# A change to a kernel

A Trainium2 kernel in raw Bass. Each change is traced through the code before it is run; then its result is given, and at the end why.

## The inputs

From the reference program:

~~~python
D_MODEL = 1024
BATCH = 1
SEQ = 256
DEPTH = 2
N_HEADS = 8
HEAD_DIM = 64
ATTN_WIDTH = N_HEADS * HEAD_DIM
CONV_WIDTH = 512
CONV_K = 31
DILATED_GROUPS = ((128, 1), (512, 4), (2048, 16))
BLK = 128
ROPE_THETA = 10000.0
N_EXPERT_GROUPS = 4
EXPERTS_PER_GROUP = 8
N_EXPERTS = N_EXPERT_GROUPS * EXPERTS_PER_GROUP
EXPERT_FF = 512
TOP_K_IN_GROUP = 2
MOE_BLOCK = 128
PLE_DIM = 256
EPS = 1e-6
NEG_INF = -1e30
W_IN_SPLITS = (ATTN_WIDTH, 2 * ATTN_WIDTH, 3 * ATTN_WIDTH,
               3 * ATTN_WIDTH + CONV_WIDTH, 3 * ATTN_WIDTH + 2 * CONV_WIDTH,
               3 * ATTN_WIDTH + 2 * CONV_WIDTH + D_MODEL)
W_IN_COLS = 3 * ATTN_WIDTH + 2 * CONV_WIDTH + 2 * D_MODEL
DEPTH_2 = 1
D_RNN = 1344
LRU_BLOCKS = 4
LRU_BLOCK_W = D_RNN // LRU_BLOCKS
CONV_W = 4
LRU_C = 8.0
N_HEADS_2 = 16
N_KV_GROUPS = 4
HEADS_PER_GROUP = N_HEADS_2 // N_KV_GROUPS
CMP_BLOCK = 32
CMP_STRIDE = 16
SEL_BLOCK = 64
N_SELECT = 16
WINDOW = 512
PHI_HIDDEN = 256
Q_BLOCK = 32
SEL_FORCED = 1e4
def setup_inputs(seed=0):
    out = dict(first_inputs(seed))
    for name, value in second_inputs(seed + 1).items():
        if name != "x":
            out[name + "_2"] = value
    return out
def setup_inputs(seed=0):
    import zlib
    import numpy as np
    out = dict(_drawn_inputs(seed))
    spreads = {}
    factors = {'b_route_group': 2.852,
     'gate_a_b_2': 8.0,
     'gate_x_b_2': 4.384,
     'phi_k_pe_2': 8.0,
     'phi_v_pe_2': 3.797,
     'q_norm_2': 8.0,
     'kc_norm_2': 8.0,
     'ks_norm_2': 8.0,
     'kw_norm_2': 8.0}
    for name, (base, spread) in spreads.items():
        noise = np.random.default_rng([zlib.crc32(name.encode()), seed]).standard_normal(out[name].shape)
        drawn = base * np.exp(spread * noise) if base else spread * noise
        out[name] = __import__('jax').numpy.asarray(drawn.astype(out[name].dtype))
    for name, factor in factors.items():
        out[name] = (out[name] * factor).astype(out[name].dtype)
    return out
~~~

## The kernel

This version passes the check below. Parts that the changes do not touch are left out, as marked.

~~~python
from contextlib import ExitStack
import concourse.bass as bass
import numpy as np
from concourse import mybir
F32 = mybir.dt.float32
U32 = mybir.dt.uint32
ALU = mybir.AluOpType
ACT = mybir.ActivationFunctionType
AX_X = mybir.AxisListType.X
P = 128
T = 256
TT = T // P
D = 1024
DC = D // P
BANK = 512
# ... lines 16 to 18 left out
DEPTH = 2
# ... lines 20 to 25 left out
GROUPS, PER_GROUP, FF = 4, 8, 512
EXPERTS = GROUPS * PER_GROUP
FC = FF // P
SLOTS = 32
QUAD = P // SLOTS
QUADS = EXPERTS // QUAD
QUAD_SLABS = DC + FC
PLE = 256
ROUTES = GROUPS + EXPERTS
DILATED = ((128, 1), (512, 4), (2048, 16))
# ... lines 36 to 56 left out
C_ID, C_MASK, C_COS, C_SIN, C_HEAD, C_IOTA, C_SEEN = 0, 128, 512, 768, 1024, 1152, 1160
# ... lines 58 to 62 left out
def constants():
    c = np.zeros((P, C_COLS), np.float32)
    c[:, C_ID:C_ID + P] = np.eye(P)
    for n, off in enumerate((0, P, 0)):
        d = off + np.arange(P)[:, None] - np.arange(P)[None, :]
        count = sum(((d >= 0) & (d % dil == 0) & (d <= win)).astype(np.float32) for win, dil in DILATED)
# ... lines 69 to 147 left out
RING, EXTRA = 6, 3
SLAB = 4096
class Slabs:
    def __init__(self):
        self.slot, self.before, self.nth, self.shape, self.name = [], [], [], [], []
        self.last = {s: None for s in range(RING + EXTRA)}
        self.count = {s: 0 for s in range(RING + EXTRA)}
        self.first = {}
# ... lines 156 to 166 left out
    def until(self, consumed):
        n = 0
        while n < len(self.slot) and (self.before[n] is None or self.before[n] <= consumed):
            n += 1
        return n
def plan():
    s = Slabs()
    ring, second = range(RING), range(3)
    for l in range(DEPTH):
# ... lines 176 to 180 left out
        for _ in range(2):
            s.add((l, "w_out"), ring, P, DC, BANK)
        m0 = len(s.slot)
# ... lines 184 to 192 left out
        for _ in range(2):
            s.add((l, "ple_gate"), tail, P, DC, BANK)
    for n in ("u_rnn", "u_gate"):
        for _ in range(3):
# ... lines 197 to 200 left out
        for _ in range(k):
            s.add(n, second, P, DC, BANK)
    for _ in range(4):
# ... lines 204 to 207 left out
        for _ in range(2):
            s.add(n, second, P, DC, BANK)
    for _ in range(8):
        s.add("mlp_in", second, P, DC, BANK)
    for _ in range(8):
        s.add("mlp_out", second, P, 4, D)
    return s
def weight_stream(a):
    slabs = []
    def put(w):
# ... lines 218 to 255 left out
    down = np.asarray(a["w_mlp_out_2"][0])
# ... lines 257 to 267 left out
def clear(nc, sems):
    nums = sorted(s.num for s in sems)
    assert nums == list(range(nums[0], nums[0] + len(nums)))
    nc.sync.sem_clear(range(nums[0], nums[-1] + 1))
    nc.all_engine_barrier()
class Store:
    def __init__(self, nc, ctx, stream):
        self.nc, self.stream, self.slabs = nc, stream, plan()
        self.ring = ctx.enter_context(nc.sbuf_tensor("ring", [P, RING, SLAB], F32))
# ... lines 277 to 286 left out
    def issue(self, sp, until):
        while self.issued < until:
            i = self.issued
            rows, chunks, cols = self.slabs.shape[i]
            s, before = self.slabs.slot[i], self.slabs.before[i]
            if before is not None and before >= self.known:
                sp.wait_ge(*self.freed[before])
            sp.dma_start(self.slot(s)[0:rows, 0:chunks * cols], self.stream[i, 0:rows, 0:chunks * cols]).then_inc(self.landed[s], 16)
            self.issued += 1
    def wait(self, pe, i):
        pe.wait_ge(self.landed[self.slabs.slot[i]], 16 * self.slabs.nth[i])
        return self.view(i)
    def free(self, i, sem, value):
        assert i == len(self.freed)
        self.freed.append((sem, value))
    def next_block(self):
        self.known = len(self.freed)
# ... lines 304 to 309 left out
class Layers:
    def __init__(self, nc, ctx, keep, store, pT, lpar, most):
        self.nc, self.keep, self.store, self.most = nc, keep, store, most
        self.sems = []
        self.xT, self.hT, self.sq, self.const, self.ps = (keep[k] for k in ("xT", "hT", "sq", "const", "ps"))
        self.pT, self.lpar = pT, lpar
        def sb(name, shape, dt=F32):
            return ctx.enter_context(nc.sbuf_tensor("l_" + name, shape, dt))
        def sem(name):
            self.sems.append(ctx.enter_context(nc.semaphore("l_" + name)))
            return self.sems[-1]
# ... lines 321 to 325 left out
        self.top = sb("top", [P, TT, 2, 8])
        self.topi = sb("topi", [P, TT, 2, 8], U32)
        self.gate = sb("gate", [P, TT, EXPERTS + 2])
        self.place = sb("place", [P, TT, EXPERTS + 2])
# ... lines 330 to 342 left out
        self.S, self.E, self.PT = (work[:, 2048 + 768 * i:2816 + 768 * i].rearrange(three, c=2) for i in range(3))
        self.htok = work[:, 0:2048].rearrange("p (t n) -> p t n", t=TT)
        self.y_slots = work[:, 2048:3072]
        self.pick = work[:, 3072:3328].rearrange("p (t j s) -> p t j s", t=TT, j=QUAD)
        self.pick_gate = work[:, 3328:3584].rearrange("p (t j s) -> p t j s", t=TT, j=QUAD)
        self.put = [work[:, 3584 + T * i:3840 + T * i] for i in range(2)]
        self.silu_slots = work[:, 4096:4608]
        self.hid_slots = work[:, 4608:5120]
        self.hidT = work[:, 5120:5632].rearrange(three, c=FC)
        flat_sq = self.sq[:].rearrange("p c n -> p (c n)")
        self.x_slots = [flat_sq[:, DC * P * i:DC * P * (i + 1)].rearrange(three, c=DC) for i in range(2)]
# ... lines 354 to 357 left out
        for stage, bs in dict(ple=(0, 1, 2, 3), mean_ple=(7,), ple_gate=(4, 5, 6, 7),
# ... lines 359 to 361 left out
                              htok=(0, 1, 2, 3), place=(4,), turn=(0, 1, 2, 3)).items():
# ... lines 363 to 366 left out
        self.emptied = {s: sem("emptied_" + s) for s in stages}
        self.squares = {n: sem("squares_" + n) for n in ("mix", "ffn", "ple")}
        self.normed = {n: sem("normed_" + n) for n in ("mix", "ffn", "ple")}
        (self.dve_steps, self.act_steps, self.x_plus, self.centred, self.conv_act, self.rope_raw,
# ... lines 371 to 374 left out
         self.y_right, self.part_filled, self.part_added) = (sem(n) for n in (
# ... lines 376 to 387 left out
    def bank(self, stage, i=0):
# ... lines 389 to 399 left out
    def mean(self, pe, claim, src, chunks_, sem_ready, stage, step=4):
# ... lines 401 to 406 left out
    def project(self, pe, claim, i, stage, n0, src):
        w = self.store.wait(pe, i)
        _, kc, n = self.store.slabs.shape[i]
# ... lines 410 to 418 left out
    def squares_and_root(self, act, name, before, each):
        for h in range(2):
            if before is not None:
                act.wait_ge(before, each[h])
            self.nc.scalar.activation(self.sq[:, 4 * h:4 * h + 4, :], self.xT[:, 4 * h:4 * h + 4, :], ACT.Square).then_inc(self.squares[name], 1)
        act.wait_ge(self.filled["mean_" + name], 1)
        self.nc.scalar.activation(self.stat, self.bank("mean_" + name)[:, 0:T], ACT.Sqrt, bias=self.const[:, C_EPS:C_EPS + 1],
                                  scale=1.0 / D).then_inc(self.emptied["mean_" + name], 1)
# ... lines 427 to 433 left out
    def ple_tensor(self, pe, claim, layer):
        nc, first = self.nc, self.store.slabs.first
# ... lines 436 to 447 left out
    def ple_vector(self, dve, step, layer):
        vec = self.nc.vector
        self.normalise(dve, step, layer, "ple")
        for b in range(4):
# ... lines 452 to 456 left out
            x = flat(self.xT[:, pair(b), :])
            vec.tensor_tensor(x, x, y, ALU.add).then_inc(self.x_plus, 1)
    def ple_block(self, layer):
        store = self.store
        with self.nc.Block(no_gpsimd_drain=True) as block:
            @block.tensor
            def _(pe):
                self.ple_tensor(pe, self.claimer(pe), layer)
            @block.scalar
            def _(act):
                self.ple_scalar(act)
            @block.vector
            def _(dve):
                self.ple_vector(dve, Chain(dve, self.dve_steps), layer)
            @block.sync
# ... lines 472 to 478 stand in the diff
        hT, xT, sq, const = self.hT, self.xT, self.sq, self.const
        qk, v, attn, conv, u, raw, rot, sig, S, E, PT = (self.qk, self.v, self.attn, self.conv, self.u, self.raw, self.rot, self.sig,
                                                         self.S, self.E, self.PT)
# ... lines 482 to 487 stand in the diff
                claim = self.claimer(pe)
                if inputs is not None:
                    inputs.wait(pe)
                if wait is not None:
                    wait.wait_rest(pe)
                if layer:
                    self.ple_tensor(pe, claim, layer - 1)
                self.mean(pe, claim, sq, DC, self.squares["mix"], "mean_mix")
                pe.wait_ge(self.normed["mix"], DC)
                for stage in ("cu", "cg", "q", "k"):
                    self.project(pe, claim, first[layer, stage], stage, 0, hT)
                w = store.wait(pe, first[layer, "v"])
# ... lines 500 to 504 left out
                store.free(first[layer, "v"], filled["v"], TT)
                for stage in ("ga", "gb"):
                    for n in range(2):
                        self.project(pe, claim, first[layer, stage] + n, stage, 2 * n, hT)
# ... lines 509 to 517 left out
                def prob_t(h):
# ... lines 519 to 523 left out
                    nc.tensor.transpose(out[:, T:3 * P], e[:, T:3 * P], ident).then_inc(filled["probT"], 1)
# ... lines 525 to 559 left out
                for b in range(4):
                    out = claim("htok", b)
                    t, half = b // 2, b % 2
                    for c in range(4):
                        mm = nc.tensor.transpose(out[:, c * P:(c + 1) * P], hT[:, 4 * half + c, t * P:(t + 1) * P], ident)
                    mm.then_inc(filled["htok"], 1)
                out = claim("place", 0)
                pe.wait_ge(self.mask_ready, 1)
                upto, one = const[:, C_UPTO:C_UPTO + P], const[:, C_ONE:C_ONE + P]
                nc.tensor.matmul(out[:, 0:EXPERTS], upto, gate_over[:, 0, :], start=True, stop=True)
                nc.tensor.matmul(out[:, EXPERTS:2 * EXPERTS], one, gate_over[:, 0, :], start=True, stop=False)
                nc.tensor.matmul(out[:, EXPERTS:2 * EXPERTS], upto, gate_over[:, 1, :], start=False, stop=True)
# ... lines 572 to 577 stand in the diff
                if inputs is not None:
                    inputs.wait(act)
                if layer:
                    self.ple_scalar(act)
                self.squares_and_root(act, "mix", self.x_plus if layer else None, (2, 4))
                for b in range(2):
                    act.wait_ge(filled["cg"], b + 1)
                    nc.scalar.activation(sig[:, b], bank("cg", b)[:], ACT.Sigmoid).then_inc(emptied["cg"], 1)
                for n, stage in enumerate(("q", "k")):
                    for b in range(2):
# ... lines 588 to 591 left out
                        for g in range(4):
                            o = g ^ 1
                            step(nc.scalar.copy(rot[32 * g:32 * g + 32, b], src[32 * o:32 * o + 32, :]))
                        nc.scalar.copy(raw[:, b], src[:]).then_inc(self.rope_raw, 1)
                for t in range(TT):
                    act.wait_ge(filled["v"], t + 1)
                    nc.scalar.copy(v[:, t], bank("v", t)[:]).then_inc(emptied["v"], 1)
# ... lines 599 to 602 left out
                for h in range(HEADS + 1):
# ... lines 604 to 612 left out
                    if h >= 1:
# ... lines 614 to 617 left out
                        nc.scalar.copy(PT[:, g % 2], bank("probT", g)[:, 0:3 * P]).then_inc(emptied["probT"], 1)
                        if g % 2 and g >= 3:
                            c = g // 2 - 1
                            act.wait_ge(filled["o"], 2 * c + 2)
                            nc.scalar.copy(attn[:, c, :], bank("o", c)[:, 0:T]).then_inc(emptied["o"], 1)
                act.wait_ge(filled["o"], HEADS)
                nc.scalar.copy(attn[:, AC - 1, :], bank("o", AC - 1)[:, 0:T]).then_inc(emptied["o"], 1)
                act.wait_ge(filled["ln_var"], 1)
                nc.scalar.activation(self.stat, bank("ln_var")[:, 0:T], ACT.Sqrt, bias=const[:, C_EPS:C_EPS + 1], scale=1.0 / CW)\
                    .then_inc(emptied["ln_var"], 1)
                for c in range(CC):
                    act.wait_ge(self.ln_done, c + 1)
                    nc.scalar.activation(conv[:, c, :], conv[:, c, :], ACT.Silu, bias=param(layer, "ln_conv_b", c),
                                         scale=param(layer, "ln_conv_g", c)).then_inc(self.conv_act, 1)
                self.squares_and_root(act, "ffn", emptied["w_out"], (4, 4))
                for b in range(4):
                    act.wait_ge(filled["htok"], b + 1)
                    nc.scalar.copy(self.htok[:, b // 2, b % 2 * BANK:(b % 2 + 1) * BANK], bank("htok", b)[:]).then_inc(emptied["htok"], 1)
                act.wait_ge(self.lmax_ready, 1)
                for t in range(TT):
                    nc.scalar.activation(rt[:, t, 4:8], logit[:, t, 0:GROUPS], ACT.Exp, bias=rt[:, t, 0:1],
# ... lines 639 to 644 stand in the diff
                vec = nc.vector
                step(vec.memset(u[:, :, 0:TAPS - 1], 0.0))
                step(vec.memset(gate[:, :, EXPERTS:], 0.0))
                step(vec.memset(place[:, :, EXPERTS:], 0.0))
                if inputs is not None:
                    inputs.wait(dve)
                if layer:
# ... lines 652 to 760 left out
                vec.tensor_scalar(rt[:, :, 0:1], top[:, :, 0, 0:1], -1.0, None, ALU.mult).then_inc(self.lmax_ready, 1)
# ... lines 762 to 773 left out
                vec.tensor_tensor(rt[:, :, 20:21], top[:, :, 1, 1:2], top[:, :, 1, 0:1], ALU.subtract).then_inc(self.pair_ready, 1)
# ... lines 775 to 793 left out
                                               rt[:, t, 24 + g:25 + g], None, ALU.mult))
                step.settle()
                own, placed = gate[:, :, 0:EXPERTS], place[:, :, 0:EXPERTS]
                vec.tensor_scalar(gate_over[:], own, 0.0, None, ALU.is_gt).then_inc(self.mask_ready, 1)
                dve.wait_ge(self.mask_ready, 1)
                dve.wait_ge(filled["place"], 1)
                upto = bank("place")[:, 0:TT * EXPERTS].rearrange("p (t e) -> p t e", t=TT)
                step(vec.tensor_tensor(placed, upto, gate_over[:], ALU.mult))
                step(vec.tensor_reduce(top[0:1, 0, 0, 0:1], bank("place")[0:1, 2 * EXPERTS:3 * EXPERTS], AX_X, ALU.max))
                step.settle()
# ... lines 804 to 926 stand in the diff
                    return x[:, :, QUAD * q:QUAD * (q + 1)].unsqueeze(3).broadcast_to([P, TT, QUAD, SLOTS])
                def choose(q):
                    if q:
                        dve.wait_ge(self.x_filled, 2 * q)
                        dve.wait_ge(self.put_filled, q)
                    vec.tensor_tensor(pick, ids, quad_of(self.place, q), ALU.is_equal).then_inc(self.pick_ready, 1)
                    dve.wait_ge(self.pick_ready, q + 1)
                    vec.tensor_tensor(pick_gate, pick, quad_of(self.gate, q), ALU.mult).then_inc(self.pick_gate_ready, 1)
                def add_parts(q):
                    for b in range(4):
                        dve.wait_ge(self.part_filled, 4 * q + b + 1)
                        x = flat(xT[:, pair(b), :])
                        vec.tensor_tensor(x, x, ps[6 + b % 2][:], ALU.add).then_inc(self.part_added, 1)
                choose(0)
                for q in range(QUADS):
                    if q < QUADS - 1:
                        choose(q + 1)
                    if q:
                        add_parts(q - 1)
                    dve.wait_ge(self.gu_silu, q + 1)
                    vec.tensor_tensor(hid_slots, ps[1][:], silu_slots, ALU.mult).then_inc(self.hid_ready, 1)
                    dve.wait_ge(self.slab_used, (q + 1) * QUAD_SLABS)
                    vec.tensor_copy(y_slots[:, BANK:], ps[3][:]).then_inc(self.y_right, 1)
# ... lines 950 to 955 stand in the diff
        nc, store, ps = self.nc, self.store, self.ps
        filled, emptied = self.filled, self.emptied
        m0 = store.slabs.first[layer, "moe"]
        slabs = store.stream[m0:m0 + QUADS * QUAD_SLABS].rearrange("(q j) p n -> q j p n", j=QUAD_SLABS)
        ident = self.const[:, C_ID:C_ID + P]
        def weights(j):
            c = FC if j == 2 else DC
            return store.extra[:, j].rearrange("p (c n) -> p c n", c=c)
        with nc.Block(no_gpsimd_drain=True) as block:
            @block.sync
            def _(sp):
                with sp.Fori(0, QUADS) as q:
                    for m in range(QUAD):
                        for j in range(3):
                            sp.wait_ge(filled["down" if j == 2 else "gate_up"], q * (4 * QUAD) + (m * 4 + 4))
                            one = slabs[bass.ds(q, 1), :, :, m * D:(m + 1) * D].rearrange("b j p n -> p (b j) n")
                            w = one[:, DC:] if j == 2 else one[:, 0:DC, j * FF:(j + 1) * FF]
                            sp.dma_start(weights(j), w).then_inc(self.over_landed[j], 16)
            @block.tensor
            def _(pe):
                pe.sem_inc(emptied["gate_up"], 4)
                pe.sem_inc(emptied["down"], 4)
                pe.sem_inc(filled["gate_up"], 4)
                pe.sem_inc(filled["down"], 4)
                with pe.Fori(0, EXPERTS) as e:
                    pe.wait_ge(self.over_landed[0], (e + 1) * 16)
                    pe.wait_ge(self.over_landed[1], (e + 1) * 16)
                    for f in range(FC):
                        pe.wait_ge(emptied["gate_up"], e * 4 + (f + 1))
                        for half in range(2):
                            for k in range(DC):
                                mm = nc.tensor.matmul(ps[f][:, half * T:(half + 1) * T], weights(half)[:, k, f * P:(f + 1) * P],
                                                      self.hT[:, k, :], start=(k == 0), stop=(k == DC - 1))
                        mm.then_inc(filled["gate_up"], 1)
                    pe.wait_ge(self.over_landed[2], (e + 1) * 16)
                    pe.wait_ge(emptied["gate_up"], e * 4 + 8)
                    for t in range(TT):
                        for half in range(2):
                            n = 2 * t + half
                            pe.wait_ge(emptied["down"], e * 4 + (n + 1))
                            for k in range(FC):
                                mm = nc.tensor.matmul(ps[4 + n][:], self.hid[:, k, t * P:(t + 1) * P],
                                                      weights(2)[:, k, half * BANK:(half + 1) * BANK],
                                                      start=(k == 0), stop=(k == FC - 1))
                            mm.then_inc(filled["down"], 1)
                pe.wait_ge(emptied["down"], EXPERTS * 4 + 4)
                for b in range(4):
                    for m in range(2):
                        for t in range(TT):
                            c = 2 * b + m
                            mm = nc.tensor.transpose(self.bank("turn", b)[:, m * T + t * P:m * T + (t + 1) * P],
                                                     self.yacc[:, t, c * P:(c + 1) * P], ident)
                    mm.then_inc(filled["turn"], 1)
            @block.gpsimd
            def _(pool):
                nc.gpsimd.memset(self.yacc, 0.0).then_inc(self.zeroed, 1)
            @block.scalar
            def _(act):
                with act.Fori(0, EXPERTS) as e:
                    for f in range(FC):
                        act.wait_ge(filled["gate_up"], e * 4 + (f + 5))
                        nc.scalar.activation(self.silu[:, f], ps[f][:, 0:T], ACT.Silu).then_inc(self.silu_ready, 1)
            @block.vector
            def _(dve):
                vec = nc.vector
                dve.wait_ge(self.zeroed, 1)
                with dve.Fori(0, EXPERTS) as e:
                    for f in range(FC):
                        dve.wait_ge(self.silu_ready, e * 4 + (f + 1))
                        vec.tensor_tensor(self.hid[:, f, :], ps[f][:, T:2 * T], self.silu[:, f], ALU.mult).then_inc(emptied["gate_up"], 1)
                    dve.wait_ge(emptied["down"], e * 4 + 4)
                    for t in range(TT):
                        for half in range(2):
                            n = 2 * t + half
                            dve.wait_ge(filled["down"], e * 4 + (n + 5))
                            y = self.yacc[:, t, half * BANK:(half + 1) * BANK]
                            vec.scalar_tensor_tensor(y, ps[4 + n][:], self.gate_over[:, t, bass.ds(e, 1)], y,
                                                     ALU.mult, ALU.add).then_inc(emptied["down"], 1)
                for b in range(4):
                    dve.wait_ge(filled["turn"], b + 1)
                    x = flat(self.xT[:, pair(b), :])
# ... lines 1037 to 1046 stand in the diff
        nc.end_ifs()
def second_block(nc, ctx, keep, store, par, bpar, bias_tiles, out):
    def sb(name, shape, dt=F32):
        return ctx.enter_context(nc.sbuf_tensor("b_" + name, shape, dt))
    sems = []
    def sem(name):
        sems.append(ctx.enter_context(nc.semaphore("b_" + name)))
        return sems[-1]
    xT, hT, sq, const, ps = (keep[k] for k in ("xT", "hT", "sq", "const", "ps"))
    eps = const[:, C_EPS:C_EPS + 2]
    ident = const[:, C_ID:C_ID + P]
    w2k = par[:, B_W2K:B_W2V].rearrange("p (c n) -> p c n", c=2)
    w2v = par[:, B_W2V:B_GN].rearrange("p (c n) -> p c n", c=2)
    late = sb("late", [P, B_COLS - B_EARLY])
    w_gn = late[:, 0:B_CMP - B_GN].rearrange("p (c n) -> p c n", c=DC)
    cbias = late[:, B_CMP - B_GN:].rearrange("p (t h c) -> p t h c", t=TT, h=H2)
    sp_ = sb("softplus", [P, 8, RC])
    free = store.ring[:, 3:RING].rearrange("p a n -> p (a n)")
    region_r, region_x = free[:, 0:6144], free[:, 6144:9252]
    qn = free[:, 9252:11300].rearrange("p (c n) -> p c n", c=DC)
    tmp = free[:, 11300:12068].rearrange("p (c n) -> p c n", c=RB)
# ... lines 1068 to 1076 left out
    S, E, PT = soft[:, 0], soft[:, 1], soft[:, 2]
# ... lines 1078 to 1120 left out
    for stage, count in stages.items():
# ... lines 1122 to 1127 left out
    def bank(stage, i=0):
        return ps[banks[stage, i]]
    filled = {s: sem("filled_" + s) for s in stages}
    emptied = {s: sem("emptied_" + s) for s in stages}
# ... lines 1132 to 1141 left out
    with nc.Block(no_gpsimd_drain=True) as block:
        @block.tensor
        def _(pe):
# ... lines 1145 to 1152 left out
            def weights(i):
                return store.wait(pe, i)
# ... lines 1155 to 1161 left out
            def head_means(name, b):
# ... lines 1163 to 1165 left out
                nc.tensor.matmul(out[:, 0:x.shape[1]], const[:, C_HEAD:C_HEAD + P], x, start=True, stop=True).then_inc(filled["mean_" + name], 1)
# ... lines 1167 to 1306 left out
            def prob_t(i):
# ... lines 1308 to 1312 left out
                nc.tensor.transpose(out[:, T:3 * P], e[:, T:3 * P], ident).then_inc(filled["probT"], 1)
# ... lines 1314 to 1345 left out
            for s in range(8):
                w = weights(S_OF["mlp_out"] + s)
                pe.wait_ge(squared, 2 * s + 2)
                for k in range(4):
                    for b in range(4):
                        t, half = b // 2, b % 2
# ... lines 1352 to 1355 left out
            for b in range(4):
                t, half = b // 2, b % 2
# ... lines 1358 to 1362 left out
        def _(act):
            step = Chain(act, act_steps)
            sc_act = nc.scalar.activation
            def norm(name):
                for h in range(2):
                    sc_act(sq[:, 4 * h:4 * h + 4, :], xT[:, 4 * h:4 * h + 4, :], ACT.Square).then_inc(squares[name], 1)
# ... lines 1369 to 1376 left out
            for b in range(RC // 2):
                act.wait_ge(filled["u_rnn"], b + 1)
                nc.scalar.copy(u_pad[:, 2 * b:2 * b + 2, RTAPS - 1:], bank("u_rnn", b)[0:RP].rearrange(three, c=2)).then_inc(emptied["u_rnn"], 1)
# ... lines 1380 to 1403 left out
            def heads(name, dst, b):
# ... lines 1405 to 1407 left out
                nc.scalar.copy(dst, src).then_inc(emptied[name], 1)
# ... lines 1409 to 1420 left out
            nc.scalar.copy(flat(vn[:, 0]), bank("vs")[:]).then_inc(emptied["vs"], 1)
# ... lines 1422 to 1426 left out
            nc.scalar.copy(flat(vn[:, 1]), bank("vw")[:]).then_inc(emptied["vw"], 1)
# ... lines 1428 to 1450 left out
            for b in range(2):
                act.wait_ge(filled["pcT"], b + 1)
                nc.scalar.copy(flat(pcT[:, 2 * b:2 * b + 2, :]), bank("pcT", b)[:]).then_inc(emptied["pcT"], 1)
            N = 2 * H2
            for i in range(N + 1):
# ... lines 1456 to 1462 left out
                if i >= 1:
# ... lines 1464 to 1467 left out
                    nc.scalar.copy(PT[:, g % 2], bank("probT", g)[:, 0:3 * P]).then_inc(emptied["probT"], 1)
                    if g % 4 == 1 and g >= 5:
                        c = g // 4 - 1
                        act.wait_ge(filled["o"], 4 * c + 4)
                        nc.scalar.copy(attn[:, c, :], bank("o", c)[:, 0:T]).then_inc(emptied["o"], 1)
            act.wait_ge(filled["o"], N)
            nc.scalar.copy(attn[:, DC - 1, :], bank("o", DC - 1)[:, 0:T]).then_inc(emptied["o"], 1)
# ... lines 1475 to 1481 left out
            for b in range(4):
                act.wait_ge(filled["mlp_out"], b + 1)
                nc.scalar.copy(outtok[:, b // 2, b % 2 * BANK:(b % 2 + 1) * BANK], bank("mlp_out", b)[:]).then_inc(emptied["mlp_out"], 1)
        @block.vector
        def _(dve):
# ... lines 1487 to 1564 left out
                vec.scalar_tensor_tensor(dst, dst, param(name.removesuffix("_") + "_norm_2"), rstd[:, 0:k],
                                         ALU.mult, ALU.mult).then_inc(normed[name], 1)
# ... lines 1567 to 1663 left out
        def _(sp):
            sp.dma_start(late[:], bpar[:, B_EARLY:]).then_inc(late_in, 16)
            store.issue(sp, S_OF["y_a"] + 3)
            sp.wait_ge(y_ready, RBLOCKS)
            sp.dma_start(bias3.rearrange("p h n -> p (h n)"), bias_tiles).then_inc(bias_in, 16)
            store.issue(sp, len(store.slabs.slot))
            for b in range(4):
                sp.wait_ge(emptied["mlp_out"], b + 1)
                t, half = b // 2, b % 2
                sp.dma_start(out[0, t * P:(t + 1) * P, half * BANK:(half + 1) * BANK],
                             outtok[:, t, half * BANK:(half + 1) * BANK]).then_inc(stored, 16)
            sp.wait_ge(stored, 64)
    return sems
class Inputs:
# ... lines 1678 to 1680 left out
    def first(self, sp):
        for dst, src in self.early:
            sp.dma_start(dst, src).then_inc(self.now, 16)
    def rest(self, sp):
        for dst, src in self.late:
            sp.dma_start(dst, src).then_inc(self.then, 16)
    def wait(self, eng):
        eng.wait_ge(self.now, 16 * len(self.early))
    def wait_rest(self, eng):
        eng.wait_ge(self.then, 16 * len(self.late))
def build(nc, dram, out):
    with ExitStack() as ctx:
        def sb(name, shape, dt=F32):
            return ctx.enter_context(nc.sbuf_tensor(name, shape, dt))
        keep = dict(xT=sb("xT", [P, DC, T]), hT=sb("hT", [P, DC, T]), sq=sb("sq", [P, DC, T]), const=sb("const", [P, C_COLS]))
        keep["ps"] = [ctx.enter_context(nc.psum_tensor(f"ps{i}", [P, BANK], F32)) for i in range(BANKS)]
        bpar = sb("bpar", [P, B_EARLY])
        most = sb("most", [1, 1], U32)
        store = Store(nc, ctx, dram["stream"])
        with ExitStack() as one:
            lpar = one.enter_context(nc.sbuf_tensor("lpar", [P, DEPTH * L_COLS], F32))
            pT = one.enter_context(nc.sbuf_tensor("pT", [P, DEPTH, PLE // P, T], F32))
            inputs = Inputs(ctx, nc, [(flat(keep["xT"]), dram["xT"]), (keep["const"][:], dram["table"]), (lpar[:], dram["lpar"])],
                            [(pT[:].rearrange("p l c n -> p (l c n)"), dram["pT"]), (bpar[:], dram["bpar"][:, 0:B_EARLY])])
            layers = Layers(nc, one, keep, store, pT, lpar, most)
            layers.layer(0, inputs)
            layers.layer(1, wait=inputs)
            layers.ple_block(1)
            clear(nc, layers.sems)
        store.extra = None
        with ExitStack() as two:
            second_block(nc, two, keep, store, bpar, dram["bpar"], dram["bias"], out)
def kernel(**inputs):
# ... lines 1714 to 1717 left out
    tables = dict(table=constants(), lpar=layer_parameters(inputs), stream=weight_stream(inputs))
    tables["bpar"], tables["bias"] = second_parameters(inputs)
    tables["xT"] = columns_of_rows(np.asarray(inputs["x"][0]))
    tables["pT"] = np.concatenate([columns_of_rows(np.asarray(inputs["p"][l, 0])) for l in range(DEPTH)], axis=1)
    for name, a in tables.items():
        a = np.ascontiguousarray(a)
        arrays[f"in_{name}"] = a
        dram[name] = nc.dram_tensor(f"in_{name}", a.shape, mybir.dt.from_np(a.dtype), kind="ExternalInput").ap()
# ... lines 1726 to 1729 left out
~~~

## The check

Each version is built for the chip and then run in the instruction-level simulator with its race detector on. The run must end, and the outputs must be finite and agree with the reference within bounds. A version can fail by a data race, a semaphore race, a deadlock, NaN or inf, wrong values, a read of memory that it has not written, or a refusal by the build. The simulator fills memory that was never written with NaN and refuses most reads of bytes that still belong to an earlier tile. The race detector takes semaphore waits and drains, with what follows from them, as order. Queue order serves between TensorE's matmuls and transposes, except in the row-tile case below; on another engine it does not order a compute instruction's write after an earlier compute instruction's read, whatever the distance. It also counts as data races, when nothing orders them, two engines on one PSUM bank and 32-partition quadrant, reads included; two matmuls from different row tiles of one tiling mode into one bank and quadrant; and two Pool instructions in which different Q7 cores both read or both write the same 16 partitions, the cores being counted from each operand's start partition. A wait on an engine's compute instruction covers its earlier compute instructions. Most reads of SBUF or PSUM bytes last written under another tensor's name are refused, padding included.

## Change 1, to the kernel above

~~~diff
--- before.py
+++ after.py
@@ -472,7 +472,7 @@
             def _(sp):
                 store.issue(sp, store.slabs.until(store.slabs.first["u_rnn"] - 1))
         self.store.next_block()
-    def front_block(self, layer, inputs=None, wait=None):
+    def layer_block(self, layer, inputs=None, wait=None):
         nc, store, first = self.nc, self.store, self.store.slabs.first
         ident = self.const[:, C_ID:C_ID + P]
         bank, filled, emptied, param = self.bank, self.filled, self.emptied, self.param
@@ -482,6 +482,10 @@
         smax, ssum = self.small[:, 0].rearrange("p (a b) -> p a b", a=2), self.small[:, 1].rearrange("p (a b) -> p a b", a=2)
         gates_ab, merged = self.gates_ab, sq
         logit, rt, top, topi, gate, place, gate_over = self.logit, self.rt, self.top, self.topi, self.gate, self.place, self.gate_over
+        ps = self.ps
+        m0 = store.slabs.first[layer, "moe"]
+        htok, x_slots, y_slots, pick, pick_gate, put = self.htok, self.x_slots, self.y_slots, self.pick, self.pick_gate, self.put
+        silu_slots, hid_slots, hidT = self.silu_slots, self.hid_slots, self.hidT
         with nc.Block(no_gpsimd_drain=True) as block:
             @block.tensor
             def _(pe):
@@ -572,6 +576,84 @@
                 nc.tensor.matmul(out[0:1, 2 * EXPERTS:3 * EXPERTS], one[:, 0:1], gate_over[:, 0, :], start=True, stop=False)
                 nc.tensor.matmul(out[0:1, 2 * EXPERTS:3 * EXPERTS], one[:, 0:1], gate_over[:, 1, :], start=False, stop=True)\
                     .then_inc(filled["place"], 1)
+                for stage, n in (("htok", 4), ("place", 1)):
+                    pe.wait_ge(emptied[stage], n)
+                gate_bank, up_bank, y_banks, side_banks, part_banks = ps[0], ps[1], ps[2:4], ps[4:6], ps[6:8]
+                def gather(q):
+                    pe.wait_ge(self.pick_ready, q + 1)
+                    if q:
+                        pe.wait_ge(self.put_copied, q)
+                    for half in range(2):
+                        for c in range(DC // 2):
+                            for t in range(TT):
+                                k = half * (DC // 2) + c
+                                mm = nc.tensor.matmul(side_banks[half][:, c * P:(c + 1) * P], htok[:, t, k * P:(k + 1) * P],
+                                                      pick[:, t].rearrange("p j s -> p (j s)"), start=(t == 0), stop=(t == TT - 1))
+                        mm.then_inc(self.x_filled, 1)
+                    pe.wait_ge(self.pick_gate_ready, q + 1)
+                    pe.wait_ge(self.x_copied, 2 * q + 1)
+                    for t in range(TT):
+                        mm = nc.tensor.transpose(side_banks[0][:, t * P:(t + 1) * P], pick_gate[:, t].rearrange("p j s -> p (j s)"), ident)
+                    mm.then_inc(self.put_filled, 1)
+                def combine(q):
+                    pe.wait_ge(self.put_copied, q + 1)
+                    pe.wait_ge(self.y_left, q + 1)
+                    pe.wait_ge(self.y_right, q + 1)
+                    for b in range(4):
+                        n = 4 * q + b
+                        if n >= 2:
+                            pe.wait_ge(self.part_added, n - 1)
+                        for m in range(2):
+                            c = 2 * b + m
+                            mm = nc.tensor.matmul(part_banks[b % 2][:, m * T:(m + 1) * T], y_slots[:, c * P:(c + 1) * P], put[q % 2],
+                                                  start=True, stop=True)
+                        mm.then_inc(self.part_filled, 1)
+                def gate_up(q, c):
+                    i = m0 + q * QUAD_SLABS + c
+                    w = store.wait(pe, i)
+                    for out, n0 in ((gate_bank, 0), (up_bank, FF)):
+                        for j in range(QUAD):
+                            js = slice(SLOTS * j, SLOTS * (j + 1))
+                            mm = nc.tensor.matmul(out[js, :], x_slots[q % 2][:, c, js], w[:, 0, j * D + n0:j * D + n0 + FF],
+                                                  start=(c == 0), stop=(c == DC - 1))
+                    mm.then_inc(self.slab_used, 1)
+                    store.free(i, self.slab_used, i - m0 + 1)
+                def down(q, f):
+                    i = m0 + q * QUAD_SLABS + DC + f
+                    w = store.wait(pe, i)
+                    for half in range(2):
+                        for j in range(QUAD):
+                            js = slice(SLOTS * j, SLOTS * (j + 1))
+                            mm = nc.tensor.matmul(y_banks[half][js, :], hidT[:, f, js], w[:, 0, j * D + half * BANK:j * D + (half + 1) * BANK],
+                                                  start=(f == 0), stop=(f == FC - 1))
+                    mm.then_inc(self.slab_used, 1)
+                    store.free(i, self.slab_used, i - m0 + 1)
+                gather(0)
+                for q in range(QUADS):
+                    pe.wait_ge(self.x_copied, 2 * q + 2)
+                    if q:
+                        pe.wait_ge(self.hid_ready, q)
+                    for c in range(DC):
+                        gate_up(q, c)
+                        if c == 0 and q:
+                            combine(q - 1)
+                    if q < QUADS - 1:
+                        if q:
+                            pe.wait_ge(self.hidT_ready, q)
+                        gather(q + 1)
+                    pe.wait_ge(self.hid_ready, q + 1)
+                    if q < QUADS - 1:
+                        pe.wait_ge(self.x_copied, 2 * q + 4)
+                    for f in range(FC):
+                        mm = nc.tensor.transpose(side_banks[1][:, f * P:(f + 1) * P], hid_slots[:, f * P:(f + 1) * P], ident)
+                    mm.then_inc(self.turned_hid, 1)
+                    pe.wait_ge(self.hidT_ready, q + 1)
+                    if q:
+                        pe.wait_ge(self.y_left, q)
+                        pe.wait_ge(self.y_right, q)
+                    for f in range(FC):
+                        down(q, f)
+                combine(QUADS - 1)
             @block.scalar
             def _(act):
                 step = Chain(act, self.act_steps)
@@ -639,6 +721,26 @@
                                          accum_out=rt[:, t, 1:2]).then_inc(self.lexp_ready, 1)
                 act.wait_ge(self.pair_ready, 1)
                 nc.scalar.activation(rt[:, :, 21:22], rt[:, :, 20:21], ACT.Exp).then_inc(self.pexp_ready, 1)
+                def gathered(q):
+                    for half in range(2):
+                        act.wait_ge(self.x_filled, 2 * q + half + 1)
+                        nc.scalar.copy(x_slots[q % 2][:, half * 4:(half + 1) * 4].rearrange("p c s -> p (c s)"), ps[4 + half][:]).then_inc(self.x_copied, 1)
+                    act.wait_ge(self.put_filled, q + 1)
+                    if q >= 2:
+                        act.wait_ge(self.part_filled, 4 * (q - 1))
+                    nc.scalar.copy(put[q % 2], ps[4][:, 0:T]).then_inc(self.put_copied, 1)
+                gathered(0)
+                for q in range(QUADS):
+                    act.wait_ge(self.slab_used, q * QUAD_SLABS + DC)
+                    nc.scalar.activation(silu_slots, ps[0][:], ACT.Silu).then_inc(self.gu_silu, 1)
+                    if q < QUADS - 1:
+                        gathered(q + 1)
+                    act.wait_ge(self.turned_hid, q + 1)
+                    nc.scalar.copy(hidT.rearrange("p f s -> p (f s)"), ps[5][:]).then_inc(self.hidT_ready, 1)
+                    act.wait_ge(self.slab_used, (q + 1) * QUAD_SLABS)
+                    if q:
+                        act.wait_ge(self.part_filled, 4 * q)
+                    nc.scalar.copy(y_slots[:, 0:BANK], ps[2][:]).then_inc(self.y_left, 1)
             @block.vector
             def _(dve):
                 step = Chain(dve, self.dve_steps)
@@ -804,123 +906,6 @@
                 vec.tensor_copy(self.most[:], top[0:1, 0, 0, 0:1]).then_inc(emptied["place"], 1)
                 step(vec.scalar_tensor_tensor(gate_over[:], placed, float(SLOTS), own, ALU.is_gt, ALU.mult))
                 step.settle()
-            @block.sync
-            def _(sp):
-                if inputs is not None:
-                    inputs.first(sp)
-                    store.issue(sp, 2)
-                    inputs.rest(sp)
-                store.issue(sp, store.slabs.until(first[layer, "moe"] - 1))
-        self.store.next_block()
-    def moe_block(self, layer):
-        nc, store = self.nc, self.store
-        ident, const, ps, xT = self.const[:, C_ID:C_ID + P], self.const, self.ps, self.xT
-        m0 = store.slabs.first[layer, "moe"]
-        htok, x_slots, y_slots, pick, pick_gate, put = self.htok, self.x_slots, self.y_slots, self.pick, self.pick_gate, self.put
-        silu_slots, hid_slots, hidT = self.silu_slots, self.hid_slots, self.hidT
-        with nc.Block(no_gpsimd_drain=True) as block:
-            @block.tensor
-            def _(pe):
-                gate_bank, up_bank, y_banks, side_banks, part_banks = ps[0], ps[1], ps[2:4], ps[4:6], ps[6:8]
-                def gather(q):
-                    pe.wait_ge(self.pick_ready, q + 1)
-                    if q:
-                        pe.wait_ge(self.put_copied, q)
-                    for half in range(2):
-                        for c in range(DC // 2):
-                            for t in range(TT):
-                                k = half * (DC // 2) + c
-                                mm = nc.tensor.matmul(side_banks[half][:, c * P:(c + 1) * P], htok[:, t, k * P:(k + 1) * P],
-                                                      pick[:, t].rearrange("p j s -> p (j s)"), start=(t == 0), stop=(t == TT - 1))
-                        mm.then_inc(self.x_filled, 1)
-                    pe.wait_ge(self.pick_gate_ready, q + 1)
-                    pe.wait_ge(self.x_copied, 2 * q + 1)
-                    for t in range(TT):
-                        mm = nc.tensor.transpose(side_banks[0][:, t * P:(t + 1) * P], pick_gate[:, t].rearrange("p j s -> p (j s)"), ident)
-                    mm.then_inc(self.put_filled, 1)
-                def combine(q):
-                    pe.wait_ge(self.put_copied, q + 1)
-                    pe.wait_ge(self.y_left, q + 1)
-                    pe.wait_ge(self.y_right, q + 1)
-                    for b in range(4):
-                        n = 4 * q + b
-                        if n >= 2:
-                            pe.wait_ge(self.part_added, n - 1)
-                        for m in range(2):
-                            c = 2 * b + m
-                            mm = nc.tensor.matmul(part_banks[b % 2][:, m * T:(m + 1) * T], y_slots[:, c * P:(c + 1) * P], put[q % 2],
-                                                  start=True, stop=True)
-                        mm.then_inc(self.part_filled, 1)
-                def gate_up(q, c):
-                    i = m0 + q * QUAD_SLABS + c
-                    w = store.wait(pe, i)
-                    for out, n0 in ((gate_bank, 0), (up_bank, FF)):
-                        for j in range(QUAD):
-                            js = slice(SLOTS * j, SLOTS * (j + 1))
-                            mm = nc.tensor.matmul(out[js, :], x_slots[q % 2][:, c, js], w[:, 0, j * D + n0:j * D + n0 + FF],
-                                                  start=(c == 0), stop=(c == DC - 1))
-                    mm.then_inc(self.slab_used, 1)
-                    store.free(i, self.slab_used, i - m0 + 1)
-                def down(q, f):
-                    i = m0 + q * QUAD_SLABS + DC + f
-                    w = store.wait(pe, i)
-                    for half in range(2):
-                        for j in range(QUAD):
-                            js = slice(SLOTS * j, SLOTS * (j + 1))
-                            mm = nc.tensor.matmul(y_banks[half][js, :], hidT[:, f, js], w[:, 0, j * D + half * BANK:j * D + (half + 1) * BANK],
-                                                  start=(f == 0), stop=(f == FC - 1))
-                    mm.then_inc(self.slab_used, 1)
-                    store.free(i, self.slab_used, i - m0 + 1)
-                gather(0)
-                for q in range(QUADS):
-                    pe.wait_ge(self.x_copied, 2 * q + 2)
-                    if q:
-                        pe.wait_ge(self.hid_ready, q)
-                    for c in range(DC):
-                        gate_up(q, c)
-                        if c == 0 and q:
-                            combine(q - 1)
-                    if q < QUADS - 1:
-                        if q:
-                            pe.wait_ge(self.hidT_ready, q)
-                        gather(q + 1)
-                    pe.wait_ge(self.hid_ready, q + 1)
-                    if q < QUADS - 1:
-                        pe.wait_ge(self.x_copied, 2 * q + 4)
-                    for f in range(FC):
-                        mm = nc.tensor.transpose(side_banks[1][:, f * P:(f + 1) * P], hid_slots[:, f * P:(f + 1) * P], ident)
-                    mm.then_inc(self.turned_hid, 1)
-                    pe.wait_ge(self.hidT_ready, q + 1)
-                    if q:
-                        pe.wait_ge(self.y_left, q)
-                        pe.wait_ge(self.y_right, q)
-                    for f in range(FC):
-                        down(q, f)
-                combine(QUADS - 1)
-            @block.scalar
-            def _(act):
-                def gathered(q):
-                    for half in range(2):
-                        act.wait_ge(self.x_filled, 2 * q + half + 1)
-                        nc.scalar.copy(x_slots[q % 2][:, half * 4:(half + 1) * 4].rearrange("p c s -> p (c s)"), ps[4 + half][:]).then_inc(self.x_copied, 1)
-                    act.wait_ge(self.put_filled, q + 1)
-                    if q >= 2:
-                        act.wait_ge(self.part_filled, 4 * (q - 1))
-                    nc.scalar.copy(put[q % 2], ps[4][:, 0:T]).then_inc(self.put_copied, 1)
-                gathered(0)
-                for q in range(QUADS):
-                    act.wait_ge(self.slab_used, q * QUAD_SLABS + DC)
-                    nc.scalar.activation(silu_slots, ps[0][:], ACT.Silu).then_inc(self.gu_silu, 1)
-                    if q < QUADS - 1:
-                        gathered(q + 1)
-                    act.wait_ge(self.turned_hid, q + 1)
-                    nc.scalar.copy(hidT.rearrange("p f s -> p (f s)"), ps[5][:]).then_inc(self.hidT_ready, 1)
-                    act.wait_ge(self.slab_used, (q + 1) * QUAD_SLABS)
-                    if q:
-                        act.wait_ge(self.part_filled, 4 * q)
-                    nc.scalar.copy(y_slots[:, 0:BANK], ps[2][:]).then_inc(self.y_left, 1)
-            @block.vector
-            def _(dve):
                 vec = nc.vector
                 ids = const[:, C_SLOT:C_SLOT + SLOTS].unsqueeze(1).unsqueeze(1).broadcast_to([P, TT, QUAD, SLOTS])
                 def quad_of(x, q):
@@ -950,6 +935,11 @@
                 add_parts(QUADS - 1)
             @block.sync
             def _(sp):
+                if inputs is not None:
+                    inputs.first(sp)
+                    store.issue(sp, 2)
+                    inputs.rest(sp)
+                store.issue(sp, store.slabs.until(first[layer, "moe"] - 1))
                 store.issue(sp, store.slabs.until(m0 + QUADS * QUAD_SLABS - 1))
         self.store.next_block()
     def over_block(self, layer):
@@ -1037,10 +1027,9 @@
                     vec.tensor_tensor(x, x, self.bank("turn", b)[:], ALU.add)
     def layer(self, layer, inputs=None, wait=None):
         nc = self.nc
-        self.front_block(layer, inputs, wait)
+        self.layer_block(layer, inputs, wait)
+        clear(nc, self.sems)
         count = nc.values_load(self.most[0:1, 0:1], min_val=0, max_val=T)
-        self.moe_block(layer)
-        clear(nc, self.sems)
         with nc.If(count > SLOTS):
             self.over_block(layer)
             clear(nc, self.sems)
~~~

### Trace

1. The diff, hunk by hunk.
- Hunk 1 renames `front_block` to `layer_block`.
- Hunk 2 binds `ps`, `m0`, `htok`, `x_slots`, `y_slots`, `pick`, `pick_gate`, `put`, `silu_slots`, `hid_slots`, `hidT`.
- Hunk 3 appends the TensorE expert code (banks ps[0] to ps[7]) after the `place` matmuls, behind two new waits: `emptied["htok"]` >= 4 and `emptied["place"]` >= 1.
- Hunk 4 appends the ScalarE expert code after the `pexp_ready` activation.
- Hunk 5 removes the block end, the front sync section, one `store.next_block()` and the `moe_block` head; the VectorE expert code now follows `step.settle()`.
- Hunk 6 puts the front `store.issue` calls ahead of the expert `store.issue`.
- Hunk 7 moves `values_load(self.most)` behind the block and `clear`.

2. What the removed boundary gave. All front work on TensorE, ScalarE and VectorE ended before any expert work began. Every conflicting pair of front access and expert access, TensorE's own pairs apart, now needs a wait or a drain. The candidates are PSUM banks, `work` aliases, `sq`, `gate`/`place`, `xT`, ring slots and `most`.

3. Names. `xT` and `const` come from `hT, xT, sq, const = ...` in the front code. The Python loop `for stage, n in (("htok", 4), ("place", 1))` binds locals only. `for out, n0 in ...` sits inside `gate_up` and is local there. No name is unbound in the printed lines.

4. PSUM banks 0 to 3. `htok=(0, 1, 2, 3)`: ScalarE reads them with `nc.scalar.copy(self.htok[...], bank("htok", b)[:]).then_inc(emptied["htok"], 1)`, four times. Does `gate_up(0, 0)` write ps[0], ps[1] during those reads? `pe.wait_ge(emptied["htok"], 4)` precedes it. The same wait orders the SBUF `htok` writes before the reads in `gather(0)`. Four increments per layer meet the value 4, and `clear(nc, self.sems)` resets the count after each layer.

5. PSUM bank 4. `place=(4,)` is `side_banks[0]`. VectorE reads it in `vec.tensor_tensor(placed, upto, gate_over[:], ALU.mult)` and `vec.tensor_reduce(top[0:1, 0, 0, 0:1], bank("place")[0:1, 64:96], ...)`, then `step.settle()`, then the `most` copy increments `emptied["place"]`. `pe.wait_ge(emptied["place"], 1)` therefore covers both reads before `gather(0)` overwrites ps[4].

6. Banks 5, 6, 7. The last front stage on them is in left-out lines. `gather(0)` waits `pick_ready` >= 1, an increment on a VectorE instruction after all front VectorE work, so every earlier VectorE bank read is covered. `emptied["htok"]` >= 4 covers all ScalarE work up to the fourth `htok` copy. After that copy ScalarE runs only the two `Exp` forms on `rt` and `logit`; `logit` sits in SBUF or PSUM by a left-out line, and its VectorE consumer waits on `lexp_ready` are left out as well. Those activations feed `gate`, which VectorE computes before `pick_ready`.

7. `pick` = work[3072:3328] and `pick_gate` = work[3328:3584]. Front aliases: `S` = 2048:2816, `E` = 2816:3584, `PT` = 3584:4352. So `choose(0)` overwrites `E`, last read by `nc.tensor.transpose(..., e[:, T:3 * P], ident)` in `prob_t` and written by ScalarE. Is the write ordered? VectorE passed `dve.wait_ge(filled["place"], 1)`, an increment on a later TensorE matmul, which covers the transposes. ScalarE's writes of `E` precede those transposes. VectorE's own earlier accesses to `E` precede the last `step.settle()`; `Chain` is left out, and its use before dependent reads shows it as a wait on the stepped instructions, a wait covering earlier ones.

8. Reads in `choose(0)`. `quad_of(self.place, 0)` reads `placed`, written under `step(...)` and settled. `quad_of(self.gate, 0)` reads `gate`, settled before `gate_over` was formed. The final `scalar_tensor_tensor(gate_over[:], ...)` is stepped and settled right before `choose(0)`. No same-engine read stays open here.

9. `x_slots` alias `sq`: slot 0 is flat 0:1024, slot 1 is 1024:2048. ScalarE's `gathered(0)` writes slot 0 after `x_filled` >= 1. Last front users of `sq`: ScalarE's own `Square` for "ffn" (write), the TensorE mean (read), and `merged` (VectorE write, TensorE read). `x_filled` increments on a TensorE matmul later than those reads, and that matmul follows `emptied["htok"]` >= 4, which covers the `Square` writes, and `pick_ready`, which covers `merged`. The chain closes at `act.wait_ge(self.x_filled, 2 * q + half + 1)`.

10. Remaining `work` regions. `put[0]` = 3584:3840 overlaps `PT`, written after `put_filled` >= 1. `put[1]` = 3840:4096 follows `put_filled` >= 2. `silu_slots` = 4096:4608 follows `slab_used` >= 8. `hid_slots` follows `gu_silu` >= 1, `hidT` follows `turned_hid` >= 1, `y_slots` = 2048:3072 (over `S`, `E`) follows `slab_used` >= 12 on both engines. Each increment descends from `gather(0)`, which step 6 placed after the front VectorE and ScalarE work.

11. `xT`. `add_parts(0)` writes `xT` after `part_filled` >= 1. The front readers are ScalarE's `Square` (before the `htok` copies) and VectorE's normalise and its adds into `xT`; all lie upstream of `gather(0)`, hence of `combine(0)`.

12. Ring slots without the middle `next_block()`. `self.known` keeps its value K from before the layer. In `issue`, `if before is not None and before >= self.known: sp.wait_ge(*self.freed[before])`. Expert slabs whose `before` is a front slab were issued without a wait; now they wait on that slab's `(sem, value)`. Is the entry present? The tensor section is traced before the sync section, so `freed` holds indices up to m0 + 95, and `until(m0 + 8 * 12 - 1)` = `until(m0 + 95)` needs no more. `assert i == len(self.freed)` holds as the frees keep their order: `gate_up(0, 0)` frees m0, `down(7, 3)` frees m0 + 7*12 + 8 + 3 = m0 + 95.

13. Are those waits satisfiable? The first `issue` is unchanged. By the definition of `until(m0 - 1)`, it already covers every slab up to the first with `before` >= m0; a later slab with a smaller `before`, if there is one, would wait on a front count, reached earlier and not cleared inside the block. Slab m0 + k waits `slab_used` >= before - m0 + 1, with before < m0 + k, which TensorE reaches without that slab. No cycle appears.

14. Expert loop counts. The semaphores start at 0 for the expert part as long as the front code does not use them, and no clear stood between the two old blocks, so values are the same. Trip 0: `x_copied` >= 2, `slab_used` 8 then 12. Trip 7: `combine(6)` waits `part_added` up to 4*6+3-1 = 26, supplied by `add_parts(5)` (24) and `add_parts(6)`, which runs at VectorE trip 7 after `part_filled` 25 upward; n = 26 needs 25, met after b = 0. The counts interlock.

15. `most`. VectorE writes it inside the block; `values_load` now follows the block end and `clear` with `nc.all_engine_barrier()`. The next write is in the next layer's block, after the load and `If`. `min_val=0, max_val=T` is unchanged, and the count is the same value.

16. Weighing. No buffer grows and no new operand form appears. Each order lost with the boundary is restored by `emptied["htok"]`, `emptied["place"]`, `pick_ready` or `filled["place"]`. The riskiest new access is the write of ps[4] in `gather(0)` over the `place` bank, closed by `pe.wait_ge(emptied[stage], n)` with ("place", 1). Residual doubt lies in the left-out `Chain` and bank assignments. The forecast is a pass.

Verdict before the run: it passes the check (chance of passing: 82 in 100).

### Result

The version failed with a data race.

~~~text
RaceCondition: Single-core race (core 0)
WRITE(most) without proper synchronization with prior op READ(most) which is Pool_sequencer instruction #14, but this WRITE is only synchronized with Pool_sequencer instructions through #13.
Prior Instruction I-3048 :  PL TensorLoad out=[R[Pool_tmp_load_most_3047]] in=[dt.uint32@most_set:[[1, 1], [1, 1]]] 
Current Instruction I-6177 : DVE TensorCopy wait:S[l_dve_steps]>=212 out=[dt.uint32@most_set:[[1, 1], [1, 1]]] in=[dt.float32@l_top_set:[[32, 1], [1, 1]]]  update:S[l_emptied_place]++1
~~~

## Trying a fix

The message pairs the Pool sequencer's `TensorLoad` of `most` (I-3048, its instruction #14) with a later VectorE `TensorCopy` into `most` (I-6177), ordered only behind Pool through #13. I-6177 updates `l_emptied_place`, so it is the copy into `self.most[:]`; its wait on `l_dve_steps` orders VectorE steps only. The load is layer 0's, the copy layer 1's. Before the change, `values_load` stood ahead of `moe_block` and `clear`, whose `nc.all_engine_barrier()` followed every load. The last hunk moved it behind `clear`; with the `If` body skipped, no barrier stands between that load and layer 1's copy. Step 15 took program position for order. A barrier is needed after the load, on both branches. Loading between block end and `clear` supplies it without another barrier. No other printed read of `most` exists.

~~~diff
--- before.py
+++ after.py
@@ -1029,6 +1029,6 @@
         nc = self.nc
         self.layer_block(layer, inputs, wait)
+        count = nc.values_load(self.most[0:1, 0:1], min_val=0, max_val=T)
         clear(nc, self.sems)
-        count = nc.values_load(self.most[0:1, 0:1], min_val=0, max_val=T)
         with nc.If(count > SLOTS):
             self.over_block(layer)
~~~

The end of the merged block still orders the VectorE write before each load, as the end of `front_block` did, and the barrier in `clear` now orders every engine's load before layer 1's write. No buffer, count or semaphore is added; the loaded value already lived across a whole block and `clear` before the change. What remains is a fault hidden later in layer 1 or in the second block, but layer 0's merged block raised none. A pass is expected. Chance of passing: 92 in 100.

The patched version passed the check.

The run confirms that with the load between the block end and `clear`, no race on `most` is reported and no second fault shows; the patched version was not run on a chip. It cures the fault by restoring an order. Given up is only the load's place after `clear`; the merge stays. "A barrier is needed after the load, on both branches" says too much: any wait covering the load would serve, and the taken branch has its own `clear`.

## Why change 1 failed

The rule is the check's: between two engines only waits and drains, with what follows from them, give order, so a write after another engine's read needs one. Before the change, the unconditional `clear(nc, self.sems)` after `self.moe_block(layer)` put `nc.all_engine_barrier()` between each load and the next write of `most`. In `layer_block` there is no gpsimd section, so no printed wait ahead of the copy concerns Pool.

The Trainium skill, "Trainium Architecture — The Big Picture", states that engines run independently and synchronize only through semaphores, so the pair is unordered on a chip too. Harm needs Pool to lag by the whole front part of layer 1; not run.

The trace in hindsight. Step 15 reached the pair and closed it without a wait: "The next write is in the next layer's block, after the load and `If`." That is source order, not an order between engines. It checked only the write-then-read direction, which the block end and the barrier in `clear` do close.

The last hunk of the change showed the loss: the load moved from before the unconditional `clear(nc, self.sems)` to after it, leaving only the `clear` under `nc.If(count > SLOTS)`. Step 2 listed `most` as a candidate, and step 16's "Each order lost with the boundary is restored" was false for it. The deciding steps 4 and 5, on the two new waits, hold, and the patched version keeps those lines. Step 12's "Expert slabs whose `before` is a front slab were issued without a wait" is too wide: slab m0 and those after it that `until(m0 - 1)` covers were already issued in the front block, with a wait where `before` was a slab of the same front part. Only slabs left to the second `issue` could gain a wait, as step 13 has it.

To carry over. When a `values_load` is moved across a barrier and its cell is rewritten by a later layer, name the wait or barrier that stands on every path between the load and the next write, for engines without a section in the following block too. A barrier inside an `If` body does not serve the path that skips it.
